# Attention layers, then an mLSTM and Hyena block with sixteen-expert mixture

A Trainium2 kernel in Tile, and a series of changes to it. Each change is traced through the code, then its result is given.

The kernel runs two attention layers on latent and context tokens, then a block that mixes mLSTM and Hyena convolution and ends in `moe`. In `moe`, 16 experts each take 64 gathered tokens, and their weights stream by DMA through a ring of 13 tiles of 2048 columns in the order of the list `srcs`. TensorE gathers tokens by one-hot matmuls, projects them, and scatters each expert's rows back, while VectorE and ScalarE move PSUM results to SBUF and apply the gates. Results accumulate in `x3`, which is normalised and sent to `out` after the last expert. Semaphores are generated from the recorded reads and writes of each tile, and a tile's slot passes to the next tile of its tag once its readers are done.

## The inputs

The reference program's inputs, by name, type and shape:

~~~text
x: float32 [1, 512, 1024]
c: float32 [1, 1024]
ctx: float32 [1, 256, 1024]
c_ctx: float32 [1024]
w_mod: float32 [2, 1024, 6144]
b_mod: float32 [2, 6144]
norm_g: float32 [2, 4, 1024]
w_in: float32 [2, 1024, 2304]
w_out: float32 [2, 1024, 1024]
w_mlp_in: float32 [2, 1024, 4096]
w_mlp_out: float32 [2, 4096, 1024]
qk_norm_a: float32 [1, 2, 64]
diff_lambda: float32 [1, 4, 64]
diff_subln: float32 [1, 128]
sink_c: float32 [1, 8]
rpb_d: float32 [1, 8, 15, 31]
c_2: float32 [1, 1024]
w_ada_2: float32 [1, 1024, 6144]
b_ada_2: float32 [1, 6144]
g_mix_2: float32 [1, 1024]
w_in_2: float32 [1, 1024, 3600]
b_in_2: float32 [1, 3600]
conv_qk_w_2: float32 [1, 3, 1024]
conv_qk_b_2: float32 [1, 1024]
mlstm_norm_g_2: float32 [1, 512]
conv_hy_w_2: float32 [1, 3, 1536]
conv_hy_b_2: float32 [1, 1536]
hy_w1_2: float32 [1, 33, 64]
hy_b1_2: float32 [1, 64]
hy_w2_2: float32 [1, 64, 64]
hy_b2_2: float32 [1, 64]
hy_w3_2: float32 [1, 64, 2048]
hy_freq_2: float32 [1, 64]
hy_deltas_2: float32 [1, 2048]
hy_bias_2: float32 [1, 2, 512]
hyena_norm_g_2: float32 [1, 512]
w_out_2: float32 [1, 1024, 1024]
g_ffn_2: float32 [1, 1024]
w_router_2: float32 [1, 1024, 16]
w_gate_2: float32 [1, 16, 1024, 2048]
w_up_2: float32 [1, 16, 1024, 2048]
w_down_2: float32 [1, 16, 2048, 1024]
g_final_2: float32 [1024]
~~~

## The kernel

This version passes the check below. Parts that the changes do not touch are left out, as marked.

~~~python
from contextlib import ExitStack
import concourse.bass as bass
import concourse.tile as tile
from concourse import mybir
F32 = mybir.dt.float32
R32 = mybir.dt.float32r
BF16 = mybir.dt.bfloat16
AF = mybir.ActivationFunctionType
OP = mybir.AluOpType
AX = mybir.AxisListType.X
PSUM = bass.MemoryType.PSUM
DRAM = bass.MemoryType.DRAM
D = 1024
NX, NCX = 4, 2
EPS = 1e-6
class Net:
    def __init__(self, tc, T, es):
        self.tc, self.nc, self.T, self.es = tc, tc.nc, T, es
        self.pes = None
        self.bg = []
        nc = self.nc
        def pool(name, bufs=1, **k):
            return es.enter_context(tc.tile_pool(name=name, bufs=bufs, **k))
# ... lines 24 to 28 left out
        for n, b in (("raw", 3), ("whl", 5)):
            setattr(self, n, self.wes.enter_context(tc.tile_pool(name=n, bufs=b, reuse_waits="tile")))
        c = self.cpool
        self.ident = c.tile([128, 128], F32, name="ident")
        nc.sync.dma_start(self.ident, T["ident"])
        self.identr = c.tile([128, 128], R32, name="identr")
        nc.vector.tensor_copy(self.identr, self.ident)
        self.negh = c.tile([128, 16], F32, name="negh")
        nc.vector.memset(self.negh, -0.5)
        self.pick = c.tile([128, 34], F32, name="pick")
# ... lines 39 to 45 left out
    def psum_at(self, phase):
        if self.pes is not None:
            self.pes.close()
        self.pes = ExitStack()
        self.psum = self.pes.enter_context(
            self.tc.tile_pool(name=f"psum{phase}", bufs=1, space=PSUM, reuse_waits="tile"))
        self.ntp = 3 if phase[:3] == "att" else 2
    def sc(self, shape=(128, 512), dt=F32):
        return self.psum.tile(list(shape), dt, name="sc", tag="sc", bufs=3)
    def mm(self, shape=(128, 512), dt=F32):
        return self.psum.tile(list(shape), dt, name="mm", tag="mm", bufs=2)
    def tp(self, shape=(128, 512), dt=F32):
        return self.psum.tile(list(shape), dt, name="tp", tag="tp", bufs=self.ntp)
    def big(self, shape=(128, 1024), dt=F32):
        return self.psum.tile(list(shape), dt, name="big", tag="big", bufs=2)
    def split(self, hi, lo, src, scale=None):
        nc = self.nc
        if scale is None:
            nc.scalar.copy(hi, src)
            nc.vector.tensor_tensor(lo, src, hi, OP.subtract)
        else:
            nc.scalar.activation(hi, src, AF.Copy, scale=scale)
            nc.vector.scalar_tensor_tensor(lo, src, scale, hi, OP.mult, OP.subtract)
    def load_w(self, src, k0, nk, c0, w):
        t = self.raw.tile([128, nk, w], F32, name="wraw", tag="wraw")
        self.nc.sync.dma_start(
            t, src[k0 * 128:(k0 + nk) * 128, c0:c0 + w].rearrange("(k p) n -> p k n", p=128))
        return t
    def sub_w(self, view, a, b):
        hi = self.whl.tile([128, a, b], R32, name="whi", tag="whi")
        lo = self.whl.tile([128, a, b], R32, name="wlo", tag="wlo")
        self.split(hi, lo, view)
        return hi, lo
    def weights(self, src, nk, c0, w):
        out = []
        step = min(nk, 2048 // w)
        for k0 in range(0, nk, step):
            t = self.load_w(src, k0, step, c0, w)
            s = min(step, 1024 // w)
            for a in range(0, step, s):
                hi, lo = self.sub_w(t[:, a:a + s, :], s, w)
                out += [(hi[:, i, :], lo[:, i, :]) for i in range(s)]
        return out
    def mm3(self, out, lhs, rhs, first, last):
        mm = self.nc.tensor.matmul
        mm(out, lhs[0], rhs[0], start=first, stop=False)
        mm(out, lhs[0], rhs[1], start=False, stop=False)
        mm(out, lhs[1], rhs[0], start=False, stop=last)
    def rstd(self, ss, n, width=1):
        nc = self.nc
        v = self.tmp.tile([128, width], F32, name="rsv", tag="rsv", bufs=3)
        r = self.tmp.tile([128, width], F32, name="rsr", tag="rsr", bufs=4)
        nc.vector.tensor_scalar(v, ss, 1.0 / n, EPS, op0=OP.mult, op1=OP.add)
        nc.gpsimd.tensor_tensor(r, v, self.negh[:, :width], OP.pow)
        return r
    def sumsq(self, src, n):
        ss = self.tmp.tile([128, 1], F32, name="ss", tag="ss", bufs=4)
        j = self.junk.tile([128, n], BF16, name="junk", tag="junk", bufs=1)
        self.nc.scalar.activation(j, src, AF.Square, accum_out=ss)
        return ss
    def vec_cols(self, vecs, silu, name):
        nc = self.nc
        sv = self.cpool.tile([128, 8, 32], F32, name=f"sv{name}")
        nc.vector.memset(sv, 0.0)
        st = self.cpool.tile([128, 2, 8], F32, name=f"st{name}")
        for i, v in enumerate(vecs):
            nc.sync.dma_start(st[:, i, :], v.rearrange("(k p) -> p k", p=128))
            if silu:
                th = self.cpool.tile([128, 8], F32, name=f"th{name}{i}")
# ... lines 115 to 120 left out
    def mod_steps(self, sv, w, b, gains, rows_dram, rounds):
        nc = self.nc
        nv = rows_dram.shape[0]
        for r in rounds:
# ... lines 125 to 127 left out
            for k in range(8):
                t = self.raw.tile([128, 2048], F32, name="wraw", tag="wraw")
# ... lines 130 to 137 left out
    def mod_scaled(self, sv, w, b, gains, rows_dram, rounds):
        nc = self.nc
        nv = rows_dram.shape[0]
        for r in rounds:
# ... lines 142 to 144 left out
            for j in range(4):
                acc = [self.rp.tile([128, 512], F32, name="moda", tag=f"rp{1 + m}", bufs=1) for m in range(nv)]
# ... lines 147 to 163 left out
    def mod_first(self, pool, big, sv, w, b, gains, rows_dram):
# ... lines 165 to 167 left out
        bg = [pool.tile([128, 512], F32, name=f"modb{i}", tag="ev", bufs=2) for i in range(2)]
# ... lines 169 to 176 left out
        ws = [big.tile([128, 2048], F32, name="mod0", tag="mod0", bufs=5) for _ in range(8)]
# ... lines 178 to 193 left out
    def mod_bias(self, b, gains, r):
        nc = self.nc
        c = slice(r * 2048, (r + 1) * 2048)
        bg = self.tmp.tile([64, 2, 32], F32, name="modb", tag="modb", bufs=1)
# ... lines 198 to 206 left out
    def mod_rows(self, ps, bg, rows_dram, c):
        nc = self.nc
        nv = rows_dram.shape[0]
        rows = self.tmp.tile([128, 512], F32, name="rows", tag="rows", bufs=1)
# ... lines 211 to 213 left out
        y = self.tmp.tile([64, nv, 32], F32, name="mody", tag="mody", bufs=1)
# ... lines 215 to 218 left out
    def tick(self, n):
        for _ in range(n):
            while self.bg:
                if next(self.bg[0], self) is not self:
                    break
                self.bg.pop(0)
    def spread(self, pool, row, v, name, tag):
        G = pool.tile([128, D], F32, name=name, tag=tag, bufs=1)
        self.nc.sync.dma_start(G, row[v * D:(v + 1) * D].partition_broadcast(128))
        return G
    def shift(self, row, v):
        B = self.tmp.tile([128, 8], F32, name="shift", tag="shift", bufs=4)
        self.nc.sync.dma_start(B, row[v * D:(v + 1) * D].rearrange("(k p) -> p k", p=128))
        return B
    def norm_T(self, srcs, vs, A, B, hT, t0, small=False, fast=False):
        nc = self.nc
        n = len(srcs)
# ... lines 236 to 255 left out
def block1_mods(net):
    nc, T = net.nc, net.T
    sv = net.vec_cols([T["c"][0], T["c_ctx"]], True, "x")
    return [Mods(net, sv, T["w_mod"][l], T["b_mod"][l], dict(zip((1, 2, 4, 5), [T["norm_g"][l, i] for i in range(4)])),
                 2, l) for l in range(2)]
def first_tokens(net):
    T = net.T
    return ([T["x"][0, t * 128:(t + 1) * 128, :] for t in range(NX)]
            + [T["ctx"][0, t * 128:(t + 1) * 128, :] for t in range(NCX)])
def block1(net, h, x_out, mods):
    nc, T, tc = net.nc, net.T, net.tc
    es = ExitStack()
    mp = es.enter_context(tc.tile_pool(name="modp", bufs=1))
    net.rp = es.enter_context(tc.tile_pool(name="ropep", bufs=1))
    rope = mp.tile([128, 3, 2, NX, 64], F32, name="rope")
    nc.sync.dma_start(rope[:, 0], T["rope"].rearrange("c (t p) d -> p c t d", p=128))
    gqk = mp.tile([128, 2, 64], F32, name="gqk")
    nc.sync.dma_start(gqk, T["qk_norm_a"][0].partition_broadcast(128))
    gsw = mp.tile([128, 2, 64], F32, name="gsw")
# ... lines 275 to 285 left out
    for l in range(2):
        last = l == 1
        dst = []
        for t in range(NX + NCX):
            if last:
                dst.append(x_out[t * 128:(t + 1) * 128, :] if t < NX else None)
            else:
                dst.append(net.dram.tile([128, D], F32, name=f"xo{l}_{t}"))
# ... lines 294 to 298 left out
class Mods:
    def __init__(self, net, sv, w, b, gains, nv, name):
        self.net, self.a = net, (sv, w, b, gains)
        self.row = net.dram.tile([nv, 6 * D], F32, name=f"modrow{name}")
    def steps(self, rounds):
        return self.net.mod_steps(*self.a, self.row, rounds)
    def first(self, pool, big):
        return self.net.mod_first(pool, big, *self.a, self.row)
    def scaled(self, rounds):
        return self.net.mod_scaled(*self.a, self.row, rounds)
def open_h(net, name, n):
    p = net.tc.tile_pool(name=f"h{name}", bufs=1, side="right", reuse_waits="tile")
    q = p.__enter__()
    return p, [q.tile([128, 8, n * 128], R32, name=f"hT{i}") for i in range(2)]
def first_norm(net, row, modulate):
    srcs = first_tokens(net)
    with net.tc.tile_pool(name="first", bufs=1, reuse_waits="tile") as p:
        net.junk = p
        xs = [p.tile([128, D], F32, name="xt", tag="xt", bufs=6) for _ in srcs]
        def load(a, b):
            for xt, src in zip(xs[a:b], srcs[a:b]):
                net.nc.sync.dma_start(xt, src)
# ... lines 321 to 323 left out
        for t0 in range(0, len(srcs), 2):
            if t0 % NX == 0:
                A, B = net.spread(p, row[t0 // NX], 1, "mrow", "mrow0"), net.shift(row[t0 // NX], 0)
# ... lines 327 to 331 left out
def layer(net, l, last, h, mods, rope, srcs, dst, bg, nrow):
# ... lines 333 to 335 left out
    NT = NX + NCX
    W_IN, W_OUT = T["w_in"][l], T["w_out"][l]
    les = ExitStack()
    mrow = mods.row
    qpool = tc.tile_pool(name=f"qkv{l}", bufs=1, reuse_waits="tile")
    qp = qpool.__enter__()
    qkv = qp.tile([128, NT, 2304], F32, name="qkv")
# ... lines 343 to 357 left out
    apool = tc.tile_pool(name=f"att{l}", bufs=1, side="right", reuse_waits="tile")
# ... lines 359 to 376 left out
    fpool = tc.tile_pool(name=f"ffn{l}", bufs=1, reuse_waits="tile")
    fp = net.junk = fpool.__enter__()
    acc = fp.tile([128, nq, D], F32, name="acc")
    nm = 1 if last else 2
    G = [net.spread(fp, mrow[m], 2, "mrow", f"mrow{m}") for m in range(nm)]
    sq = net.tmp.tile([128, 2, 6], F32, name="sq6", tag="sq6", bufs=1)
    for h in range(2):
        c = slice(h * 512, (h + 1) * 512)
        ws = net.weights(W_OUT, 8, h * 512, 512)
        for t in range(nq):
# ... lines 387 to 391 left out
            j = fp.tile([128, D], BF16, name="junk", tag="junk", bufs=1)[:, :512]
            nc.scalar.activation(j, p, AF.Square, accum_out=sq[:, h, t:t + 1])
    mid = {}
    for t0 in (0, 2) if last else (0, 2, 4):
        n = 2
        if t0 in (0, NX):
            A, B = net.spread(fp, mrow[t0 // NX], 4, "mrow", "mrow2"), net.shift(mrow[t0 // NX], 3)
        xs = [fp.tile([128, D], F32, name="xt", tag="xt", bufs=8) for _ in range(n)]
        for i, xt in enumerate(xs):
# ... lines 401 to 406 left out
            d = net.dram.tile([128, D], F32, name=f"mid{l}_{t}")
# ... lines 408 to 410 left out
    NF = 16
# ... lines 412 to 415 left out
    def up(g):
        w1 = net.load_w(W1, 0, 8, g * 256, 256)
        hid[g] = []
        for f in range(2):
# ... lines 420 to 425 left out
            r = fp.tile([128, ntok], F32, name="relu", tag="relu", bufs=1)
            hh = fp.tile([128, ntok], R32, name="hh", tag="xt", bufs=8)
            hl = fp.tile([128, ntok], R32, name="hl", tag="xt", bufs=8)
# ... lines 429 to 432 left out
            hid[g].append((hh, hl))
    def down(gs, after=None):
        ws, hs = [], []
        for g in gs:
            w2 = net.load_w(W2, 2 * g, 2, 0, D)
            ws += [net.sub_w(w2[:, f:f + 1, :], 1, D) for f in range(2)]
            hs += hid.pop(g)
        n = len(hs)
        for t in range(nq):
            s = slice(t * 128, (t + 1) * 128)
            for h in range(2):
                c = slice(h * 512, (h + 1) * 512)
                p = net.mm()
                for f in range(n):
                    net.mm3(p, (hs[f][0][:, s], hs[f][1][:, s]),
                            (ws[f][0][:, 0, c], ws[f][1][:, 0, c]), f == 0, f == n - 1)
                if gs[0] == 0:
                    nc.vector.tensor_copy(acc[:, t, c], p)
                else:
                    nc.vector.tensor_tensor(acc[:, t, c], acc[:, t, c], p, OP.add)
            if after is not None:
                after(t)
    R = {}
    def close(t):
# ... lines 457 to 460 left out
        if t % 2 == 0:
            xp = R["x"] = net.raw.tile([128, 2, D], F32, name="wraw", tag="wraw")
# ... lines 463 to 485 left out
def rotate(net, out, src, n, tab, t):
    nc = net.nc
    q = src.rearrange("p (h d) -> p h d", d=64)
    t1 = net.rp.tile([128, n, 64], F32, name="rp1", tag="rp1", bufs=1)
    t2 = net.rp.tile([128, n, 64], F32, name="rp2", tag="rp2", bufs=1)
    C = tab[:, 0, t:t + 1, :].to_broadcast([128, n, 64])
# ... lines 492 to 495 left out
    for b in range(2):
        S = s5[:, :, b, :].unsqueeze(1).to_broadcast([128, n, 2, 16])
        nc.vector.tensor_tensor(t5[:, :, :, b, :], q5[:, :, :, 1 - b, :], S, OP.mult)
    nc.vector.tensor_tensor(out.rearrange("p (h d) -> p h d", d=64), t1, t2, OP.add)
def head_norm(net, p, n):
    nc = net.nc
    sq = net.rp.tile([128, n, 64], F32, name="rp1", tag="rp1", bufs=1)
    ss = net.tmp.tile([128, n], F32, name="hss", tag="hss", bufs=2)
# ... lines 504 to 507 left out
    qn = net.rp.tile([128, n, 64], F32, name="qn", tag="qn", bufs=1)
# ... lines 509 to 539 left out
KT = [4, 5, 0, 1, 2, 3]
def key_stack(net, qkv, c0, n):
    nc = net.nc
    kss = []
    for h in range(n):
        ks = net.ap.tile([128, 6, 2, 64], R32, name="ks", tag="ks", bufs=2)
# ... lines 546 to 549 left out
    def rest():
        st = net.ap.tile([128, n, 768], R32, name="kst", tag=f"kst{n}", bufs=1)
# ... lines 552 to 560 left out
def once(f):
    r = []
    def g():
        if not r:
            r.append(f())
        return r[0]
    return g
def queries(net, qkv, nt, c0, scale=0.125):
    nc = net.nc
    qqs = []
    for h in range(2):
        qq = net.ap.tile([128, nt, 2, 64], F32, name="qq", tag="qq", bufs=2)
# ... lines 573 to 575 left out
    def rest():
        qh = net.ap.tile([128, 2, nt * 128], R32, name="qh", tag="qh", bufs=2)
        ql = net.ap.tile([128, 2, nt * 128], R32, name="ql", tag="ql", bufs=2)
# ... lines 579 to 588 left out
def scores(net, q, t, ksts, loc, masks, tabs, sums, consts, floor=None):
# ... lines 590 to 599 left out
    for h in range(2):
        P = probs(net)
# ... lines 602 to 620 left out
def soft_consts(net):
    c = net.ap.tile([128, 2], F32, name="zt")
    net.nc.vector.memset(c[:, 0:1], 0.0)
    net.nc.vector.memset(c[:, 1:2], 3.0e38)
    return [c[:, 0:1], c[:, 1:2]]
def cols(net, n, name):
    return net.tmp.tile([128, n], F32, name=name, tag=name, bufs=8)
def probs(net):
    net.iP += 1
    if net.iP % 3:
        return net.whl.tile([128, 768], F32, name="P", tag=("whi", "wlo")[net.iP % 3 - 1])
    return net.ap.tile([128, 768], F32, name="P", tag="P", bufs=net.nP)
def evac(net, out, src):
    net.n_evac += 1
    if net.n_evac % net.evac_mod:
        net.nc.scalar.copy(out, src)
    else:
        net.nc.vector.tensor_copy(out, src)
def turned(net, parts):
    nc = net.nc
    p = net.tp((128, len(parts) * 128))
    for i, a in enumerate(parts):
        nc.tensor.transpose(p[:, i * 128:(i + 1) * 128], a, net.ident)
    pt = net.ap.tile([128, len(parts) * 128], F32, name="pt", tag="pt", bufs=3)
    evac(net, pt, p)
    return pt
# ... lines 647 to 659 left out
def finish(net, o, n, rs, out):
    nc = net.nc
    ot = net.ap.tile([128, n * 128], F32, name="ot", tag="ot", bufs=2)
    nc.scalar.copy(ot, o)
    f = net.mm((128, n, 2, 64))
    for j in range(n):
        nc.tensor.transpose(f[:, j].rearrange("p a d -> p (a d)"), ot[:, j * 128:(j + 1) * 128], net.ident)
    nc.vector.tensor_tensor(out.rearrange("p (a j d) -> p j a d", a=2, j=n), f,
                            rs.rearrange("p (a j) -> p j a", a=2).unsqueeze(3).to_broadcast([128, n, 2, 64]),
                            OP.mult)
def pipeline(net, units, ahead, every):
    pend = []
    for i, (front, back) in enumerate(units):
        net.tick(((i + 1) * every) // 100 - (i * every) // 100)
        pend.append((back, front()))
        if len(pend) > ahead:
            b, st = pend.pop(0)
            b(st)
    for b, st in pend:
        b(st)
# ... lines 680 to 701 left out
def even_attention(net, qkv, rope):
    nc, T = net.nc, net.T
    lam0 = 0.2
    lp = net.ap.tile([128, 4, 64], F32, name="lp")
    nc.sync.dma_start(lp, T["diff_lambda"][0].partition_broadcast(128))
    le = net.ap.tile([128, 2], F32, name="le")
# ... lines 708 to 711 left out
    nlam = net.ap.tile([128, 1], F32, name="nlam")
    nc.vector.tensor_tensor(nlam, le[:, 1:2], le[:, 0:1], OP.subtract)
    nc.vector.tensor_scalar(nlam, nlam, -lam0, None, op0=OP.add)
    gs = net.ap.tile([128, 128], F32, name="gs")
# ... lines 716 to 718 left out
    def soft(q, t, ksts, sums):
        return scores(net, q, t, ksts, (256, 512) if t < NX else None, [], None, sums, consts)[0]
    def unit_a(i, t, q, ks):
        g = i // 2
        def front():
            sums = cols(net, 2, "sums")
            return soft(q, t, [ks[:, 0, :]] * 2, sums), sums
        def back(st):
            Ps, sums = st
            nc.vector.reciprocal(sums, sums)
            net.evac_mod = 3
            pair_out(net, Ps, KT if t < NX else KT[:2], [640 + 64 * g] * 2, qkv, sums,
                     qkv[:, t, i * 128:i * 128 + 128])
        return front, back
    def unit_b(i, t, q, ks):
# ... lines 734 to 737 left out
        def front():
            sums = cols(net, 2, "sums")
            P = soft(q, t, [ks[:, j, :] for j in range(2)], sums)
            r = cols(net, 2, "rec")
            nc.vector.reciprocal(r, sums)
            nc.vector.scalar_tensor_tensor(r[:, 1:2], r[:, 1:2], nlam, sums[:, 0:1], OP.mult, OP.mult)
            nc.vector.scalar_tensor_tensor(P[0][:, :n], P[1][:, :n], r[:, 1:2], P[0][:, :n],
                                           OP.mult, OP.add)
            return P[0], r
        def back(st):
# ... lines 748 to 757 left out
            ot = net.ap.tile([128, 256], F32, name="ot", tag="ot", bufs=2)
            nc.scalar.activation(ot[:, :128], o, AF.Copy, scale=r[:, 0:1])
            ss = net.tmp.tile([128, 1], F32, name="ss", tag="ss", bufs=4)
# ... lines 761 to 765 left out
    def prep(n):
        if n < 4:
            if n % 2 == 0:
                ks[n] = once(key_stack(net, qkv, 512 + 32 * n, 1))
            else:
                ks[n] = ks[n - 1]
            return ks[n], queries(net, qkv, NX + NCX, 128 * n, -0.125)
        return key_stack(net, qkv, 1280 + 128 * (n - 4), 2), queries(net, qkv, NX + NCX, 256 + 128 * n, -0.125)
    def unit(n, t, cur):
        return unit_a(n, t, cur[1], cur[0]) if n < 4 else unit_b(n - 4, t, cur[1], cur[0])
    pipeline(net, mixed(prep, unit, NX + NCX), net.ahead, 50)
def odd_attention(net, qkv, rope):
    nc, T = net.nc, net.T
    identb = net.ap.tile([128, 128], BF16, name="identb")
    nc.vector.tensor_copy(identb, net.ident)
    wm = net.rp.tile([128, 2, 128], F32, name="wm", tag="rp1", bufs=1)
    nc.sync.dma_start(wm, T["wmask"])
    wmb = net.ap.tile([128, 2, 128], BF16, name="wmb")
    nc.vector.tensor_copy(wmb, wm)
    consts = soft_consts(net) + [identb]
    sink = net.ap.tile([128, 8], F32, name="sink")
    nc.sync.dma_start(sink, T["sink_c"][0].partition_broadcast(128))
    nsink = net.ap.tile([128, 8], F32, name="nsink")
    nc.vector.tensor_scalar(nsink, sink, -1.0, None, op0=OP.mult)
    cm = net.ap.tile([128, 64], F32, name="cm")
    nc.sync.dma_start(cm, T["cmask"])
    rt = net.rp.tile([120, 128], F32, name="rt", tag="rp2", bufs=1)
    nc.vector.memset(rt, 0.0)
    nc.sync.dma_start(rt[:, 48:79], T["rpb_d"][0].rearrange("h r c -> (h r) c"))
    rd = net.dram.tile([64, 120, 128], F32, name="rpb_rows")
# ... lines 796 to 803 left out
        def front():
            sums = cols(net, 2, "sums")
            Ps, nms = scores(net, q, t, [kst[:, 0, :]] * 2, (256 + 128 * lo, n), masks, None, sums, consts,
                             nsink[:, hs])
            e = cols(net, 2, "es")
            nc.vector.tensor_tensor(e, nms, sink[:, hs], OP.add)
            nc.scalar.activation(e, e, AF.Exp)
            nc.vector.tensor_tensor(sums, sums, e, OP.add)
            return Ps, sums
        def back(st):
            Ps, sums = st
            nc.vector.reciprocal(sums, sums)
            net.evac_mod = 3
            pair_out(net, Ps, kts, [640 + 64 * g] * 2, qkv, sums, qkv[:, t, i * 128:i * 128 + 128])
        return front, back
    def bias(h):
        tb = net.ap.tile([128, 14, 64], F32, name="tb", tag="tb", bufs=4)
        for a in range(2):
            src = bass.AP(tensor=rd.tensor, offset=rd.offset + (h * 15 + 1 - a) * 128 + 63,
                          ap=[[120 * 128 - 1, 64], [128, 14], [1, 64]])
            nc.sync.dma_start(tb[64 * a:64 * a + 64], src)
        nc.vector.scalar_tensor_tensor(tb, tb, -1.0, cm.unsqueeze(1).to_broadcast([128, 14, 64]),
                                       OP.mult, OP.add)
        return tb
    def unit_d(i, t, q, ks, tb):
        c = 768 + 128 * i
        def front():
            sums = cols(net, 2, "sums")
            tabs = [b[:, 6 - 2 * t:14 - 2 * t, :].rearrange("p a b -> p (a b)") for b in tb]
            return scores(net, q, t, [ks[:, j, :] for j in range(2)], (256, 512), [], tabs, sums, consts)[0], sums
        def back(st):
            Ps, sums = st
            nc.vector.reciprocal(sums, sums)
            net.evac_mod = 3
            pair_out(net, Ps, KT, [1792 + 128 * i, 1856 + 128 * i], qkv, sums, qkv[:, t, c:c + 128])
# ... lines 839 to 850 left out
    def unit(n, t, cur):
        return unit_c(n, t, cur[1], cur[0]) if n < 4 else unit_d(n - 4, t, cur[1], cur[0], cur[2])
# ... lines 853 to 875 left out
NXT = 4
HD = 128
def dft_tables(net, T, pool):
    nc = net.nc
    d = {}
    for n, k, w in (("f", 2, 512), ("i", 4, 256)):
        t = net.raw.tile([128, k, 2, w], F32, name="wraw", tag="wraw")
        nc.sync.dma_start(t, T["dft_" + n].rearrange("(k p) s n -> p k s n", p=128))
        for s in range(2):
            hl = [pool.tile([128, k, w], R32, name=f"dft_{n}{s}{i}") for i in range(2)]
# ... lines 886 to 888 left out
def sine(net, pool, p, b, fr, out):
    nc = net.nc
    n = p.shape[0]
    v = pool.tile([128, 512], F32, name="sv", tag="s0", bufs=1)[:n]
    k = pool.tile([128, 512], F32, name="sk", tag="s1", bufs=1)[:n]
# ... lines 894 to 901 left out
def hyena_spectra(net, T, start, norm):
    nc, tc = net.nc, net.tc
    K = net.dram.tile([2, 4, 2, 128, 512], F32, name="hy_spectra")
    with tc.tile_pool(name="hyf", bufs=1, reuse_waits="tile") as p:
        def filter_in(o):
            c = slice(o * 1024, (o + 1) * 1024)
            t = net.raw.tile([128, 2048], F32, name="wraw", tag="wraw")
            w3, dl = t[:, :1024], t[:, 1024:]
            for j in range(2):
                nc.sync.dma_start(w3[64 * j:64 * j + 64], T["hy_w3_2"][0, :, c])
            nc.sync.dma_start(dl, T["hy_deltas_2"][0, c].partition_broadcast(128))
            return w3, dl
        zT = p.tile([33, 512], F32, name="zT", tag="h2", bufs=1)
        nc.sync.dma_start(zT, T["hy_z"])
        w1 = p.tile([33, 64], F32, name="w1")
        nc.sync.dma_start(w1, T["hy_w1_2"][0])
        w2 = p.tile([64, 2, 64], F32, name="w2")
        cc = p.tile([128, 3], F32, name="cc")
# ... lines 920 to 923 left out
        tcol = p.tile([128, 4], F32, name="tcol")
        nc.sync.dma_start(tcol, T["hy_t"])
        t = net.raw.tile([128, 4, 2, 256], F32, name="wraw", tag="wraw")
        nc.sync.dma_start(t, T["dft_k"].rearrange("(k p) s n -> p k s n", p=128))
        skip = [p.tile([1, 512], F32, name="skip")]
# ... lines 929 to 931 left out
        h1 = p.tile([64, 512], F32, name="h1")
# ... lines 933 to 935 left out
        h2 = [p.tile([128, 512], R32, name=f"h2{i}") for i in range(2)]
        ps = net.mm()
        nc.tensor.matmul(ps, w2.rearrange("k j n -> k (j n)"), h1, start=True, stop=True)
        h2f = p.tile([128, 512], F32, name="h2f", tag="h2", bufs=1)
# ... lines 940 to 942 left out
        for s in range(2):
            hl = [p.tile([128, 4, 256], R32, name=f"dft_k{s}{i}") for i in range(2)]
# ... lines 945 to 947 left out
        def filters(o):
            w3, dl = o_in[o]
            nc.scalar.activation(dl, dl, AF.Abs)
            w3s = p.tile([128, 1024], R32, name="w3s", tag="w3s", bufs=1)
# ... lines 952 to 955 left out
            for t in range(4):
                if t % 2 == 0:
                    for x in hl:
                        x.append([net.whl.tile([128, 2, 512], R32, name=n, tag=n) for n in ("whi", "wlo")])
                hh = []
                for i in range(2):
# ... lines 962 to 965 left out
                    e = p.tile([128, 512], F32, name="e", tag=f"e{i}", bufs=2)
                    nc.scalar.activation(e, dl[:, i * 512:(i + 1) * 512], AF.Exp, scale=tcol[:, t:t + 1])
                    nc.vector.scalar_tensor_tensor(e, e, 0.05, ps, OP.add, OP.mult)
                    hh.append(e)
                for i, op in enumerate((OP.add, OP.subtract)):
                    s = p.tile([128, 512], F32, name="s", tag=f"s{i}", bufs=1)
# ... lines 972 to 975 left out
                    nc.scalar.copy(x[0][:, t % 2, :], s)
                    nc.gpsimd.tensor_tensor(x[1][:, t % 2, :], s, x[0][:, t % 2, :], OP.subtract)
        def spectra(o):
            for i in range(2):
                for s in range(2):
                    ps = []
                    for par in range(2):
                        q = net.mm() if par == 0 else net.big((128, 512))
                        for t in range(2):
                            lhs = [x[:, 2 * par + t, i * 128:(i + 1) * 128] for x in tabs[s]]
                            net.mm3(q, lhs, [r[:, t, :] for r in hls[o][s][par]], t == 0, t == 1)
                        ps.append(q)
                    ev = p.tile([128, 512], F32, name="ev", tag="ev", bufs=2)
                    nc.scalar.activation(ev, ps[0], AF.Copy, scale=1.0 / 1024)
                    for j, sg in enumerate((1.0, -1.0)):
                        k = p.tile([128, 512], F32, name="k", tag="k", bufs=3)
# ... lines 992 to 997 left out
        skip.append(p.tile([1, 512], F32, name="skip1", tag="h2", bufs=1))
# ... lines 999 to 1003 left out
def short_conv(net, pool, p, b, w, cb, turned=False):
    nc = net.nc
    u = pool.tile([128, 514], F32, name="cu", tag="cu", bufs=2)
    y = pool.tile([128, 512], F32, name="cy", tag="cy", bufs=2)
# ... lines 1008 to 1020 left out
def block2_mods(net):
    nc, T = net.nc, net.T
    sv = net.vec_cols([T["c_2"][0]], False, "y")
    return Mods(net, sv, T["w_ada_2"][0], T["b_ada_2"][0], {1: T["g_mix_2"][0], 4: T["g_ffn_2"][0]}, 1, 2)
def block2(net, x_tiles, h, K, out, mods, dbg=None):
# ... lines 1026 to 1028 left out
    W = T["w_in_2"][0]
    mp = es.enter_context(tc.tile_pool(name="modp2", bufs=1))
    ch = net.raw.tile([100, 128], F32, name="wraw", tag="wraw")
# ... lines 1032 to 1044 left out
    ccol = mp.tile([128, 100], F32, name="ccol2")
    nc.vector.tensor_copy(ccol, pb)
    def col(n, i):
        return ccol[:, place[n] + i:place[n] + i + 1]
    mrow = mods.row[0]
    mx = es.enter_context(tc.tile_pool(name="mixed2", bufs=1, reuse_waits="tile"))
    mixed = mx.tile([128, 4, 512], F32, name="mixed2")
    hes = ExitStack()
    hy = hes.enter_context(tc.tile_pool(name="hyin", bufs=1, reuse_waits="tile"))
    def hT_at(k, t):
        s = slice(t * 128, (t + 1) * 128)
        return hT[0][:, k, s], hT[1][:, k, s]
    ml_ = tc.tile_pool(name="mlstm", bufs=1, side="right", reuse_waits="tile")
    ml = ml_.__enter__()
    gn = ml.tile([128, 512], F32, name="gn", tag="qk00", bufs=1)
    nc.sync.dma_start(gn, T["mlstm_norm_g_2"][0].partition_broadcast(128))
    nc.vector.tensor_scalar(gn, gn, 0.5, None, op0=OP.mult)
    vo = ml.tile([128, 4, 4, HD + 1], F32, name="vones")
    nc.gpsimd.memset(vo[:, :, :, HD:HD + 1], 1.0)
    og = ml.tile([128, 4, 512], F32, name="og")
    for a in range(2):
        bvo = ml.tile([128, 512], F32, name="bvo", tag="cy", bufs=2)
# ... lines 1067 to 1081 left out
    def head(h):
        qk = []
        for a in range(2):
# ... lines 1085 to 1090 left out
            th = ml.tile([128, 512], F32, name="th", tag="th", bufs=1)
            nc.scalar.activation(th, y, AF.Tanh, scale=0.5)
            nc.vector.scalar_tensor_tensor(y, th, 1.0, y, OP.add, OP.mult)
            hl = [ml.tile([128, 512], R32, name="qk", tag=f"qk{a}{i}", bufs=1) for i in range(2)]
# ... lines 1095 to 1097 left out
    xs = [hy.tile([128, 4, 512], F32, name=f"x{i}") for i in range(2)]
    z = [hy.tile([128, 4, 512], R32, name=f"z{i}") for i in range(2)]
    def hx(a):
        ws = net.weights(W, 8, 2064 + 512 * a, 512)
        for b in range(4):
# ... lines 1103 to 1116 left out
            r = ml.tile([128, 2, 128], F32, name="xr", tag="xr", bufs=1)
            nc.scalar.copy(r, q[:, 2:4])
            y = xs[0] if a == 0 else ml.tile([128, 4, 128], F32, name="xz", tag="th", bufs=1)
# ... lines 1120 to 1131 left out
    with tc.tile_pool(name="hyc", bufs=1, side="right", reuse_waits="tile") as hc:
        d = dft_tables(net, T, hc)
        gh = hc.tile([128, 512], F32, name="gh")
# ... lines 1135 to 1141 left out
    rp_ = tc.tile_pool(name="x3", bufs=1, side="right", reuse_waits="tile")
    rp = rp_.__enter__()
    x3 = rp.tile([128, 4, D], F32, name="x3")
    hf = rp.tile([128, 4, D], F32, name="hf")
    wr = rp.tile([128, 8, NE], F32, name="wr")
    with tc.tile_pool(name="oproj2", bufs=1, side="right", reuse_waits="tile") as op:
        net.junk = op
        mT = [op.tile([128, 8, 512], R32, name=n) for n in ("mThi", "mTlo")]
        G1 = net.spread(op, mrow, 2, "G1", "G1")
        A, B = net.spread(rp, mrow, 4, "A2b", "rowA"), net.spread(rp, mrow, 3, "B2b", "rowB")
# ... lines 1152 to 1164 left out
        for h in range(2):
            c = slice(h * 512, (h + 1) * 512)
            ws = net.weights(T["w_out_2"][0], 8, h * 512, 512)
            for t in range(4):
# ... lines 1169 to 1172 left out
                y = op.tile([128, 512], F32, name="oy", tag="oy", bufs=2)
# ... lines 1174 to 1184 left out
                hT = rp.tile([128, 8, 128], F32, name="hfT", tag="hfT", bufs=2)
# ... lines 1186 to 1192 left out
NE, CAP, FF = 16, 64, 2048
RING = 13
def moe(net, rp, x3, hf, pl, mrow, out):
    nc, T, tc = net.nc, net.T, net.tc
    ring_ = tc.tile_pool(name="ring", bufs=RING, reuse_waits="tile")
    ring = ring_.__enter__()
    mo_ = tc.tile_pool(name="moe", bufs=1, side="right", reuse_waits="tile")
    mo = net.junk = mo_.__enter__()
    iota = mo.tile([128, CAP], F32, name="iota")
    nc.sync.dma_start(iota, T["iota"].partition_broadcast(128))
    tri = mo.tile([128, 3, 128], F32, name="tri")
    nc.sync.dma_start(tri, T["tri"])
    srcs = []
    for e in range(NE):
        for w in (T["w_gate_2"], T["w_up_2"]):
            srcs += [w[0, e, k * 128:(k + 1) * 128, :] for k in range(8)]
        wd = T["w_down_2"][0, e]
        if e < NE - 1:
            srcs += [wd[f * 256:(f + 1) * 256, :].rearrange("(a p) n -> p a n", p=128) for f in range(8)]
        else:
            srcs += [wd[g * 512:(g + 1) * 512, h * 512:(h + 1) * 512].rearrange("(a p) n -> p a n", p=128)
                     for h in range(2) for g in range(4)]
    tiles = []
    def load():
        src = srcs[len(tiles)]
        t = ring.tile([128, 2048], F32, name="mw", tag="mw")
        nc.sync.dma_start(t.rearrange("p (a n) -> p a n", n=src.shape[-1]) if len(src.shape) == 3 else t, src)
        tiles.append(t)
    used = [0]
    def weight():
        while len(tiles) <= used[0]:
            load()
        used[0] += 1
        return tiles[used[0] - 1]
    for _ in range(RING):
        load()
    a = mo.tile([128, 4, NE], F32, name="aff")
    m = cols(net, 4, "rm")
    nc.vector.tensor_reduce(m, pl, AX, OP.max)
    nc.vector.tensor_tensor(a, pl, m.unsqueeze(2).to_broadcast([128, 4, NE]), OP.subtract)
# ... lines 1233 to 1239 left out
    aT = [mo.tile([NE, 512], F32, name=f"aT{i}") for i in range(2)]
    nc.vector.tensor_copy(aT[0], pa.rearrange("p a b -> p (a b)"))
    vals = mo.tile([NE, 8], F32, name="vals")
# ... lines 1243 to 1250 left out
    mk = mo.tile([128, 4, NE], F32, name="mk")
# ... lines 1252 to 1259 left out
    def onehot(e, n, tag, bufs):
        o = mo.tile([128, 4, n * CAP], F32, name="oh", tag=tag, bufs=bufs)
        sh = [128, 4, n, CAP]
        nc.vector.tensor_tensor(o.rearrange("p t (e c) -> p t e c", c=CAP),
                                iota.unsqueeze(1).unsqueeze(1).to_broadcast(sh),
                                mk[:, :, e:e + n].unsqueeze(3).to_broadcast(sh), OP.is_equal)
        return o
    def gather(x, oh, ks, s):
        for k in ks:
            p = net.tp((128, s.stop - s.start))
            for t in range(4):
                nc.tensor.matmul(p, hf[:, t, k * 128:(k + 1) * 128], oh[:, t, s], start=(t == 0), stop=(t == 3))
            evac(net, x[:, k, s], p)
    def xs_tile():
        return mo.tile([128, 8, 4 * CAP], F32, name="xsT", tag="xsT", bufs=2)
    def combine(es):
        o = mo.tile([128, 4, 2 * CAP], F32, name="oh", tag="ohp", bufs=1)
        sh = [128, 4, CAP]
        for i, e in enumerate(es):
            v = o[:, :, i * CAP:(i + 1) * CAP]
            nc.vector.tensor_tensor(v, iota.unsqueeze(1).to_broadcast(sh),
                                    mk[:, :, e].unsqueeze(2).to_broadcast(sh), OP.is_equal)
            nc.vector.tensor_tensor(v, v, a[:, :, e].unsqueeze(2).to_broadcast(sh), OP.mult)
        q = net.tp((128, 512))
        for t in range(4):
            nc.tensor.transpose(q[:, t * 128:(t + 1) * 128], o[:, t, :], net.ident)
        ohT = mo.tile([128, 512], F32, name="ohT", tag="ohT", bufs=2)
        nc.scalar.copy(ohT, q)
        return ohT
    def add(t, h, n):
        c = slice(h * 512, (h + 1) * 512)
        p = net.mm()
        nc.tensor.matmul(p, ohT[:n, t * 128:(t + 1) * 128], yp[:n, c], start=True, stop=True)
        nc.vector.tensor_tensor(x3[:, t, c], x3[:, t, c], p, OP.add)
    xn, oh = xs_tile(), onehot(0, 1, "ohg", 1)
    G2 = net.spread(rp, mrow, 5, "G2b", "rowA")
    gf = rp.tile([128, D], F32, name="gf", tag="rowB", bufs=1)
    nc.sync.dma_start(gf, T["g_final_2"].partition_broadcast(128))
    for e in range(NE):
        if e % 4 == 0:
            xc = xn
        xs = xc[:, :, (e % 4) * CAP:(e % 4 + 1) * CAP]
        ps = []
        for i in range(2):
            p = net.big((128, 2, 512))
            for k in range(8):
                if (e, i) == (0, 0):
                    gather(xc, oh, [k], slice(0, CAP))
                t = weight()
                for b in range(2):
                    for h in range(2):
# ... lines 1311 to 1314 left out
        th = rp.tile([128, 2, 512], F32, name="th", tag="hfT", bufs=2)
        hid = rp.tile([128, 2, 512], F32, name="hid", tag="hfT", bufs=2)
        nc.scalar.activation(th, ps[0], AF.Tanh, scale=0.5)
        nc.vector.scalar_tensor_tensor(th, th, 1.0, ps[0], OP.add, OP.mult)
        nc.vector.tensor_tensor(hid, th, ps[1], OP.mult)
        if e == 0:
            oh = onehot(0, 4, "ohg", 1)
            gather(xc, oh, range(8), slice(CAP, 4 * CAP))
        elif e < NE - 4 + 1 and e % 4 != 0:
            if e % 4 == 1:
                xn, oh = xs_tile(), onehot(e + 3, 4, "ohg", 1)
            gather(xn, oh, [range(0, 3), range(3, 6), range(6, 8)][e % 4 - 1], slice(0, 4 * CAP))
        hT = mo.tile([128, 8, 128], F32, name="hT", tag="hT", bufs=1)
        for b in range(2):
            q = net.tp((128, 4, 128))
            for c in range(4):
                nc.tensor.transpose(q[:, c, :], hid[:, b, c * 128:(c + 1) * 128], net.ident)
            nc.scalar.copy(hT[:, 4 * b:4 * b + 4, :], q)
        def down(out, f, w, first, last):
            b, h0, c = f // 8, (f // 4) % 2, f % 4
            nc.tensor.matmul(out, hT[:, 4 * b + c, 64 * h0:64 * h0 + 64], w, start=first, stop=last)
        if e == NE - 1:
            break
        pd = net.mm()
        for f2 in range(8):
            t = weight()
            for f in (2 * f2, 2 * f2 + 1):
                for h in range(2):
                    col = (f % 2) * 1024 + h * 512
                    down(pd[64 * h:64 * h + 64, :], f, t[:, col:col + 512], f == 0, f == 15)
        par = e % 2
        if par == 0:
            yp = mo.tile([128, D], F32, name="yp", tag="yp", bufs=1)
            ohT = combine((e, e + 1))
        for h in range(2):
            nc.vector.tensor_tensor(yp[64 * par:64 * par + 64, h * 512:(h + 1) * 512],
                                    pd[64 * h:64 * h + 64, :], G2[64 * h:64 * h + 64, h * 512:(h + 1) * 512],
                                    OP.mult)
        if par == 1 or e == NE - 2:
            for t in range(4):
                for h in range(2):
                    add(t, h, 64 + 64 * par)
    yp = mo.tile([128, D], F32, name="yp", tag="yp", bufs=1)
    ohT = combine((e, e))
    sq = mo.tile([128, 2, 4], F32, name="sq")
    junk = mo.tile([128, 512], BF16, name="junk", tag="junk", bufs=1)
    for h in range(2):
        c = slice(h * 512, (h + 1) * 512)
        pd = net.mm()
        for g in range(4):
            t = weight()
            for i in range(4):
                r = slice(64 * (i % 2), 64 * (i % 2) + 64)
                down(pd[r], 4 * g + i, t[:, i * 512:(i + 1) * 512], 4 * g + i < 2, 4 * g + i > 13)
        nc.vector.tensor_tensor(yp[:, c], pd, G2[:, c], OP.mult)
        for t in range(4):
            add(t, h, 128)
            nc.scalar.activation(junk, x3[:, t, c], AF.Square, accum_out=sq[:, h, t:t + 1])
            if h == 0:
                nc.gpsimd.tensor_tensor(x3[:, t, c], x3[:, t, c], gf[:, c], OP.mult)
                continue
            q = cols(net, 1, "sq1")
            nc.vector.tensor_tensor(q, sq[:, 0, t:t + 1], sq[:, 1, t:t + 1], OP.add)
            r = net.rstd(q, D)
            nc.scalar.activation(x3[:, t, 0:512], x3[:, t, 0:512], AF.Copy, scale=r)
            nc.vector.scalar_tensor_tensor(x3[:, t, c], x3[:, t, c], r, gf[:, c], OP.mult, OP.mult)
            nc.sync.dma_start(out[t * 128:(t + 1) * 128, :], x3[:, t, :])
    for p in (mo_, ring_):
        p.__exit__(None, None, None)
def mlstm_gates(net, ml, T, hT, W):
# ... lines 1385 to 1387 left out
    for k in range(8):
        net.mm3(pw, ws[k], (hT[0][:, k, :], hT[1][:, k, :]), k == 0, k == 7)
    bg = ml.tile([32, 1], F32, name="bg")
    nc.sync.dma_start(bg, T["b_in_2"][0, 2048:2080].unsqueeze(1))
    gw = ml.tile([32, 512], F32, name="gw", tag="th", bufs=1)
    nc.scalar.activation(gw, pw, AF.Identity, bias=bg)
    p = net.tp((128, 4, 32))
    for t in range(4):
        nc.tensor.transpose(p[:, t, :], gw[:, t * 128:(t + 1) * 128], net.ident[:32, :32])
    gt = ml.tile([128, 4, 16], F32, name="gt")
    nc.vector.tensor_copy(gt, p[:, :, :16])
    g5 = gt.rearrange("p c (d f h) -> p c d f h", d=2, f=2)
    def small(n, w=32):
        return ml.tile([128, w], F32, name=n)
# ... lines 1402 to 1416 left out
    lf = ml.tile([128, 4, 64], F32, name="glf")
    ep = ml.tile([128, 4, 64], F32, name="gep")
    nc.gpsimd.memset(lf, 0.0)
    nc.gpsimd.memset(ep, 0.0)
    def packed(x):
        return x.rearrange("p c (d h) -> p c d h", d=2)[:, :, :, 0:4]
    lf4, ep4 = packed(lf), packed(ep)
    nc.vector.scalar_tensor_tensor(lf4, q.rearrange("p (c d h) -> p c d h", c=4, d=2), -2.0, f4, OP.mult, OP.add)
    tri = ml.tile([128, 3, 128], F32, name="tri", tag="th", bufs=1)
# ... lines 1426 to 1431 left out
    bl = ml.tile([128, 2, 4, 4], F32, name="gbl")
    tot = ml.tile([128, 2, 4, 4], F32, name="gtot")
    nc.scalar.copy(bl, pc)
    nc.scalar.copy(tot, pt)
    a = ml.tile([128, 2, 4, 4, 4], F32, name="ga")
# ... lines 1437 to 1448 left out
    NEGF = -3.0e38
    R = [ml.tile([64, 4, 192], F32, name=f"gR{i}", tag="cu", bufs=2) for i in range(2)]
# ... lines 1451 to 1460 left out
    gT = ml.tile([64, 4], F32, name="gT")
# ... lines 1462 to 1468 left out
    Mt = ml.tile([64, 512], F32, name="gM")
    M = Mt.rearrange("p (c n) -> p c n", c=4)
    nc.vector.tensor_copy(M[0:32], R[i][0:32, :, 64:192])
    nc.vector.tensor_copy(M[32:64], R[i][32:64, :, 0:128])
    cr = ml.tile([64, 4], F32, name="gcr")
# ... lines 1474 to 1484 left out
    em = ml.tile([128, 2, 4, 4], F32, name="gem")
# ... lines 1486 to 1488 left out
    msk = ml.tile([128, 2, 128], F32, name="gmask")
    nc.sync.dma_start(msk, T["trimask"])
    return dict(a=a, M=Mt, em=em, mask=msk)
def mlstm_head(net, ml, h, qk, vo, og, g, mixed):
# ... lines 1493 to 1495 left out
    for d in range(2):
# ... lines 1497 to 1499 left out
        for cs in range(4):
            Dt = ml.tile([128, 512], F32, name="Dt", tag=f"Dt{d}", bufs=4)
# ... lines 1502 to 1516 left out
    for ct in range(4):
# ... lines 1518 to 1529 left out
        y = ml.tile([128, HD], F32, name="my", tag="my", bufs=2)
        nc.scalar.activation(y, po[:, 0, 0:HD], AF.Copy, scale=r[:, 0:1])
        nc.vector.scalar_tensor_tensor(y, po[:, 1, 0:HD], r[:, 1:2], y, OP.mult, OP.add)
        ss = net.tmp.tile([128, 1], F32, name="ss", tag="ss", bufs=4)
        j = ml.tile([128, HD], F32, name="mj", tag="mj", bufs=2)
# ... lines 1535 to 1538 left out
def long_conv(net, hc, d, K, z, x, o, gh):
    nc = net.nc
    acc = [net.big((128, 2, 512)) for _ in range(2)]
    def forward(i):
        kk = hc.tile([128, 2, 512], F32, name="kk", tag="kk", bufs=3)
# ... lines 1544 to 1549 left out
        hl = [hc.tile([128, 2, 512], R32, name="yhl", tag=f"yhl{j}", bufs=2) for j in range(2)]
        for s, op in ((0, OP.add), (1, OP.subtract)):
            a = hc.tile([128, 512], F32, name="ya", tag="ya", bufs=2)
            b = hc.tile([128, 512], F32, name="yb", tag="yb", bufs=2)
# ... lines 1554 to 1558 left out
    def inverse(i, hl):
        for s in range(2):
            for t in range(2):
                net.mm3(acc[s][:, t, :], [c[:, i, t * 128:(t + 1) * 128] for c in d["i", s]], [y[:, s] for y in hl],
                        i == 0, i == 3)
# ... lines 1564 to 1570 left out
    for t in range(2):
        pq = [acc[s][:, t, :] for s in range(2)]
        if o == 0:
            for s in range(2):
                y = hc.tile([128, 512], F32, name="hz", tag="hz", bufs=2)
                w = hc.tile([128, 512], F32, name="hw", tag="hw", bufs=2)
# ... lines 1577 to 1581 left out
        w = hc.tile([128, 512], F32, name="hw", tag="hw", bufs=2)
        nc.scalar.copy(w, pq[1])
        for s, op in ((0, OP.add), (1, OP.subtract)):
            xx = x[:, 2 * s + t, :]
            y = hc.tile([128, 512], F32, name="hz", tag="hz", bufs=2)
            nc.vector.tensor_tensor(y, pq[0], w, op)
            nc.vector.tensor_tensor(y, y, xx, OP.mult)
            sq = hc.tile([128, 4, 128], F32, name="hsq", tag="hsq", bufs=2)
# ... lines 1590 to 1628 left out
def network(tc, T, out):
    with ExitStack() as es:
        net = Net(tc, T, es)
        m1 = block1_mods(net)
        big = tc.tile_pool(name="mod0", bufs=1, side="right", reuse_waits="tile")
        def norm(rest):
            def modulate():
                for _ in rest:
                    pass
                big.__exit__(None, None, None)
            return first_norm(net, m1[0].row, modulate)
        K, h = hyena_spectra(net, T, lambda p: m1[0].first(p, big.__enter__()), norm)
        x2 = net.dram.tile([512, D], F32, name="x2")
# ... lines 1642 to 1646 left out
_INS = ["x", "c", "ctx", "c_ctx", "w_mod", "b_mod", "norm_g", "w_in", "w_out", "w_mlp_in", "w_mlp_out",
# ... lines 1648 to 1651 left out
def kernel(**inputs):
# ... lines 1653 to 1659 left out
    for name, a in given.items():
        a = _np.ascontiguousarray(a)
        arrays[f"in_{name}_dram"] = a
        T[name] = nc.dram_tensor(f"in_{name}_dram", a.shape, mybir.dt.from_np(a.dtype), kind="ExternalInput").ap()
    out = nc.dram_tensor("out_0_dram", (1, 512, D), F32, kind="ExternalOutput").ap()
# ... lines 1665 to 1669 left out
~~~

## The check

Each version is built for the chip and then run in the instruction-level simulator with its race detector on. The run must end, and the outputs must be finite and agree with the reference within bounds. A version can fail by a data race (a PSUM bank conflict among them), a semaphore race, a deadlock, NaN or inf, wrong values, a read of memory that it has not written, or a refusal by the build. The simulator fills memory that was never written with NaN and refuses most reads of bytes that still belong to an earlier tile. Tile gives a tile its slot at its first write; tiles of one tag take their slots in the order in which the code first writes them, while other ready work may be reordered; a deadlock over slots is found when the kernel is built.

## Change 1, to the kernel above

~~~diff
--- before.py
+++ after.py
@@ -1338,10 +1338,13 @@
         pd = net.mm()
         for f2 in range(8):
             t = weight()
-            for f in (2 * f2, 2 * f2 + 1):
+            for a2 in range(2):
+                f = 2 * f2 + a2
+                b, h0, c = f // 8, (f // 4) % 2, f % 4
                 for h in range(2):
-                    col = (f % 2) * 1024 + h * 512
-                    down(pd[64 * h:64 * h + 64, :], f, t[:, col:col + 512], f == 0, f == 15)
+                    nc.tensor.matmul(pd[64 * h:64 * h + 64, :], hT[:, 4 * b + c, 64 * h0:64 * h0 + 64],
+                                     t[:, a2 * 1024 + h * 512:a2 * 1024 + (h + 1) * 512],
+                                     start=(f == 0), stop=(f == 15))
         par = e % 2
         if par == 0:
             yp = mo.tile([128, D], F32, name="yp", tag="yp", bufs=1)
~~~

For the experts before the last, the change writes the `down` matmul inline in the `f2` loop, with `a2` choosing the half of the weight tile. Two things are to be checked: whether the `hT` and `t` slices and the `start`/`stop` flags equal those of `down` for every `f` and `h`, and whether the names bound in the loop leave intact those that `combine` and `add` read.

`down` computes `b, h0, c = f // 8, (f // 4) % 2, f % 4` and multiplies `hT[:, 4 * b + c, 64 * h0:64 * h0 + 64]` by the slice it is given. The new lines compute the same three values from `f = 2 * f2 + a2`, so `f` still runs from 0 to 15 in order. The old column was `(f % 2) * 1024 + h * 512`. As `2 * f2` is even, `f % 2` is `a2`, and the new slice starts at the same column and is 512 wide. For `f` = 13 and `h` = 0 both forms give chunk 5, token columns 64:128 and weights from column 1024. The flags remain `f == 0` and `f == 15` for each half of `pd`.

The loop binds `a2`, `f`, `b`, `h0`, `c` and `h` in `moe`. `combine` reads `iota`, `mk` and `a`; the loop variable is `a2`, so `a` remains the affinity tile. `add` binds its own `c` and reads `ohT`, `yp` and `x3`. `down` keeps local `b`, `h0` and `c` and is defined before the `break`, so the last expert still reaches it. The matmuls are the same, in the same order.

Verdict: it passes the check.

Result: the version passed the check.

## Change 2, on top of change 1

~~~diff
--- before.py
+++ after.py
@@ -1206,12 +1206,8 @@
     for e in range(NE):
         for w in (T["w_gate_2"], T["w_up_2"]):
             srcs += [w[0, e, k * 128:(k + 1) * 128, :] for k in range(8)]
-        wd = T["w_down_2"][0, e]
-        if e < NE - 1:
-            srcs += [wd[f * 256:(f + 1) * 256, :].rearrange("(a p) n -> p a n", p=128) for f in range(8)]
-        else:
-            srcs += [wd[g * 512:(g + 1) * 512, h * 512:(h + 1) * 512].rearrange("(a p) n -> p a n", p=128)
-                     for h in range(2) for g in range(4)]
+        srcs += [T["w_down_2"][0, e, f * 256:(f + 1) * 256, :].rearrange("(a p) n -> p a n", p=128)
+                 for f in range(8)]
     tiles = []
     def load():
         src = srcs[len(tiles)]
@@ -1272,26 +1268,18 @@
             evac(net, x[:, k, s], p)
     def xs_tile():
         return mo.tile([128, 8, 4 * CAP], F32, name="xsT", tag="xsT", bufs=2)
-    def combine(es):
-        o = mo.tile([128, 4, 2 * CAP], F32, name="oh", tag="ohp", bufs=1)
-        sh = [128, 4, CAP]
-        for i, e in enumerate(es):
-            v = o[:, :, i * CAP:(i + 1) * CAP]
-            nc.vector.tensor_tensor(v, iota.unsqueeze(1).to_broadcast(sh),
-                                    mk[:, :, e].unsqueeze(2).to_broadcast(sh), OP.is_equal)
-            nc.vector.tensor_tensor(v, v, a[:, :, e].unsqueeze(2).to_broadcast(sh), OP.mult)
+    def combine(e):
+        o = onehot(e, 2, "ohp", 1)
+        o4 = o.rearrange("p t (e c) -> p t e c", c=CAP)
+        nc.vector.tensor_tensor(o4, o4, a[:, :, e:e + 2].unsqueeze(3).to_broadcast([128, 4, 2, CAP]), OP.mult)
         q = net.tp((128, 512))
         for t in range(4):
             nc.tensor.transpose(q[:, t * 128:(t + 1) * 128], o[:, t, :], net.ident)
         ohT = mo.tile([128, 512], F32, name="ohT", tag="ohT", bufs=2)
         nc.scalar.copy(ohT, q)
         return ohT
-    def add(t, h, n):
-        c = slice(h * 512, (h + 1) * 512)
-        p = net.mm()
-        nc.tensor.matmul(p, ohT[:n, t * 128:(t + 1) * 128], yp[:n, c], start=True, stop=True)
-        nc.vector.tensor_tensor(x3[:, t, c], x3[:, t, c], p, OP.add)
-    xn, oh = xs_tile(), onehot(0, 1, "ohg", 1)
+    xn, oh = xs_tile(), onehot(0, 4, "ohg", 1)
+    gather(xn, oh, range(8), slice(0, CAP))
     G2 = net.spread(rp, mrow, 5, "G2b", "rowA")
     gf = rp.tile([128, D], F32, name="gf", tag="rowB", bufs=1)
     nc.sync.dma_start(gf, T["g_final_2"].partition_broadcast(128))
@@ -1300,11 +1288,9 @@
             xc = xn
         xs = xc[:, :, (e % 4) * CAP:(e % 4 + 1) * CAP]
         ps = []
-        for i in range(2):
+        for _ in range(2):
             p = net.big((128, 2, 512))
             for k in range(8):
-                if (e, i) == (0, 0):
-                    gather(xc, oh, [k], slice(0, CAP))
                 t = weight()
                 for b in range(2):
                     for h in range(2):
@@ -1318,7 +1304,6 @@
         nc.vector.scalar_tensor_tensor(th, th, 1.0, ps[0], OP.add, OP.mult)
         nc.vector.tensor_tensor(hid, th, ps[1], OP.mult)
         if e == 0:
-            oh = onehot(0, 4, "ohg", 1)
             gather(xc, oh, range(8), slice(CAP, 4 * CAP))
         elif e < NE - 4 + 1 and e % 4 != 0:
             if e % 4 == 1:
@@ -1330,11 +1315,6 @@
             for c in range(4):
                 nc.tensor.transpose(q[:, c, :], hid[:, b, c * 128:(c + 1) * 128], net.ident)
             nc.scalar.copy(hT[:, 4 * b:4 * b + 4, :], q)
-        def down(out, f, w, first, last):
-            b, h0, c = f // 8, (f // 4) % 2, f % 4
-            nc.tensor.matmul(out, hT[:, 4 * b + c, 64 * h0:64 * h0 + 64], w, start=first, stop=last)
-        if e == NE - 1:
-            break
         pd = net.mm()
         for f2 in range(8):
             t = weight()
@@ -1348,40 +1328,23 @@
         par = e % 2
         if par == 0:
             yp = mo.tile([128, D], F32, name="yp", tag="yp", bufs=1)
-            ohT = combine((e, e + 1))
+            ohT = combine(e)
         for h in range(2):
             nc.vector.tensor_tensor(yp[64 * par:64 * par + 64, h * 512:(h + 1) * 512],
                                     pd[64 * h:64 * h + 64, :], G2[64 * h:64 * h + 64, h * 512:(h + 1) * 512],
                                     OP.mult)
-        if par == 1 or e == NE - 2:
-            for t in range(4):
-                for h in range(2):
-                    add(t, h, 64 + 64 * par)
-    yp = mo.tile([128, D], F32, name="yp", tag="yp", bufs=1)
-    ohT = combine((e, e))
-    sq = mo.tile([128, 2, 4], F32, name="sq")
-    junk = mo.tile([128, 512], BF16, name="junk", tag="junk", bufs=1)
-    for h in range(2):
-        c = slice(h * 512, (h + 1) * 512)
-        pd = net.mm()
-        for g in range(4):
-            t = weight()
-            for i in range(4):
-                r = slice(64 * (i % 2), 64 * (i % 2) + 64)
-                down(pd[r], 4 * g + i, t[:, i * 512:(i + 1) * 512], 4 * g + i < 2, 4 * g + i > 13)
-        nc.vector.tensor_tensor(yp[:, c], pd, G2[:, c], OP.mult)
+        if par == 0:
+            continue
         for t in range(4):
-            add(t, h, 128)
-            nc.scalar.activation(junk, x3[:, t, c], AF.Square, accum_out=sq[:, h, t:t + 1])
-            if h == 0:
-                nc.gpsimd.tensor_tensor(x3[:, t, c], x3[:, t, c], gf[:, c], OP.mult)
-                continue
-            q = cols(net, 1, "sq1")
-            nc.vector.tensor_tensor(q, sq[:, 0, t:t + 1], sq[:, 1, t:t + 1], OP.add)
-            r = net.rstd(q, D)
-            nc.scalar.activation(x3[:, t, 0:512], x3[:, t, 0:512], AF.Copy, scale=r)
-            nc.vector.scalar_tensor_tensor(x3[:, t, c], x3[:, t, c], r, gf[:, c], OP.mult, OP.mult)
-            nc.sync.dma_start(out[t * 128:(t + 1) * 128, :], x3[:, t, :])
+            for h in range(2):
+                c = slice(h * 512, (h + 1) * 512)
+                p = net.mm()
+                nc.tensor.matmul(p, ohT[:, t * 128:(t + 1) * 128], yp[:, c], start=True, stop=True)
+                nc.vector.tensor_tensor(x3[:, t, c], x3[:, t, c], p, OP.add)
+            if e == NE - 1:
+                r = net.rstd(net.sumsq(x3[:, t, :], D), D)
+                nc.vector.scalar_tensor_tensor(x3[:, t, :], x3[:, t, :], r, gf, OP.mult, OP.mult)
+                nc.sync.dma_start(out[t * 128:(t + 1) * 128, :], x3[:, t, :])
     for p in (mo_, ring_):
         p.__exit__(None, None, None)
 def mlstm_gates(net, ml, T, hT, W):
~~~

The change gives all experts one down-projection path, combines experts in pairs, gathers expert 0's tokens before the loop and normalises each finished row block whole. Two things are to be checked: whether `srcs` lists the ring tiles in the order and layout in which `weight()` callers read them, and whether both halves of `yp` are written before the 128-row matmul reads them.

For each expert `srcs` holds 8 gate, 8 up and 8 down blocks. The loop calls `weight()` 16 times over `k`, then 8 times over `f2`, so all 24 match in order. Down block `f2` holds rows `256 * f2` to `256 * f2 + 255`, and `load` lays it out as two runs of 1024 columns. The slice at `a2 * 1024 + h * 512` is therefore row block `2 * f2 + a2`, half `h`, which is the matmul's `f` and `h`. Expert 15 now uses this loop too.

An even expert allocates `yp`, writes rows 0:64 in both column halves and ends at `continue`. The odd expert writes rows 64:128 of the same tile before the 8 matmuls that read `yp[:, c]`. Sixteen experts make 8 whole pairs. `combine(e)` scales columns by `a[:, :, e:e + 2]`, so rows of `ohT` pair with rows of `yp`. Recorded accesses order these writes before the reads.

The first `oh` covers four experts: columns 0:64 serve the early gather and 64:256 the one at `e == 0`. At expert 15 both halves of `x3[:, t, :]` are added before `sumsq` reads them.

Verdict: it passes the check.

Result: the version passed the check.

## Change 3, on top of change 2

~~~diff
--- before.py
+++ after.py
@@ -1206,8 +1206,12 @@
     for e in range(NE):
         for w in (T["w_gate_2"], T["w_up_2"]):
             srcs += [w[0, e, k * 128:(k + 1) * 128, :] for k in range(8)]
-        srcs += [T["w_down_2"][0, e, f * 256:(f + 1) * 256, :].rearrange("(a p) n -> p a n", p=128)
-                 for f in range(8)]
+        wd = T["w_down_2"][0, e]
+        if e < NE - 1:
+            srcs += [wd[f * 256:(f + 1) * 256, :].rearrange("(a p) n -> p a n", p=128) for f in range(8)]
+        else:
+            srcs += [wd[g * 512:(g + 1) * 512, h * 512:(h + 1) * 512].rearrange("(a p) n -> p a n", p=128)
+                     for h in range(2) for g in range(4)]
     tiles = []
     def load():
         src = srcs[len(tiles)]
~~~

The change makes the last expert's entries in `srcs` blocks of 512 rows by 512 columns, while other experts keep blocks of 256 full rows. Two things are to be checked: whether `load` fills all 2048 columns of each `mw` tile for both block shapes, and whether the columns of `t` that the `pd` matmuls read hold the rows and output half they expect for every expert.

`load` views the tile with `n=src.shape[-1]`. A block of 256 full rows becomes 2 runs of 1024 columns, and a block of 512 rows by 512 columns becomes 4 runs of 512. Both fill 2048 columns, and expert 15 still supplies 8 blocks for its 8 calls over `f2`, so every read column was loaded.

The matmuls read `t[:, a2 * 1024 + h * 512:a2 * 1024 + (h + 1) * 512]`, which is run `2 * a2 + h` of a tile cut in 512s. Experts 0 to 14 find there row block `2 * f2 + a2`, half `h`. For expert 15, tile `f2` is block `g = f2 % 4` of half `f2 // 4`, so run `2 * a2 + h` is row block `4 * g + 2 * a2 + h`, always of half `f2 // 4`.

At `f2` = 0, `a2` = 0, `h` = 1 the matmul wants row block 0, right half, and gets row block 1, left half. Of 32 slices only two agree: `f2` = 0, `a2` = 0, `h` = 0, and `f2` = 7, `a2` = 1, `h` = 1. Expert 15 multiplies its hidden values by the wrong weights, and `x3` receives finite but wrong rows.

Verdict: it gives wrong values.

Result: the version gave wrong values.

~~~text
output 0 (1, 512, 1024): relative error 4.705e-01 (under 2e-2 is asked for); farthest at (0, 146, 102): -153.666748046875 for 135.4409942626953
~~~

## Change 4, to the kernel above

~~~diff
--- before.py
+++ after.py
@@ -1206,12 +1206,8 @@
     for e in range(NE):
         for w in (T["w_gate_2"], T["w_up_2"]):
             srcs += [w[0, e, k * 128:(k + 1) * 128, :] for k in range(8)]
-        wd = T["w_down_2"][0, e]
-        if e < NE - 1:
-            srcs += [wd[f * 256:(f + 1) * 256, :].rearrange("(a p) n -> p a n", p=128) for f in range(8)]
-        else:
-            srcs += [wd[g * 512:(g + 1) * 512, h * 512:(h + 1) * 512].rearrange("(a p) n -> p a n", p=128)
-                     for h in range(2) for g in range(4)]
+        srcs += [T["w_down_2"][0, e, f * 256:(f + 1) * 256, :].rearrange("(a p) n -> p a n", p=128)
+                 for f in range(8)]
     tiles = []
     def load():
         src = srcs[len(tiles)]
~~~

The change loads the last expert's down-projection weights as blocks of 256 full rows, as for the other experts. Two things are to be checked: whether `srcs` still supplies one tile for each `weight()` call, and whether the slice `t[:, i * 512:(i + 1) * 512]` in the final loop holds row block `4 * g + i` and column half `h` of `w_down_2`.

The last expert takes 16 tiles in its projections, leaves the loop at `if e == NE - 1:`, and calls `weight()` for `h` in 2 and `g` in 4, which is 8 more. The new list comprehension also gives 8 down blocks per expert, so the count of 24 holds and no call goes without a tile.

The final loop's call number is `j = 4 * h + g`, and its tile now holds rows `256 * j` to `256 * j + 255`, laid out as two runs of 1024 columns. The slice `t[:, i * 512:(i + 1) * 512]` is then row block `2 * j + i // 2`, column half `i % 2`. `down(pd[r], 4 * g + i, ...)` pairs it with hidden block `4 * g + i`, and `yp[:, c]` takes the sum as half `h`.

At `h` = 0, `g` = 0, `i` = 1 the slice is row block 0, right half, where row block 1, left half, is wanted. Of 32 slices only `h` = 0, `g` = 0, `i` = 0 and `h` = 1, `g` = 3, `i` = 3 are the wanted ones. Every column is loaded, so nothing is unwritten; expert 15 adds finite but wrong values to `x3`, and these reach `out`.

Verdict: it gives wrong values.

Result: the version gave wrong values.

~~~text
output 0 (1, 512, 1024): relative error 4.740e-01 (under 2e-2 is asked for); farthest at (0, 37, 484): -175.3119354248047 for 100.89362335205078
~~~

## Change 5, on top of change 2

~~~diff
--- before.py
+++ after.py
@@ -1288,9 +1288,11 @@
             xc = xn
         xs = xc[:, :, (e % 4) * CAP:(e % 4 + 1) * CAP]
         ps = []
-        for _ in range(2):
+        for i in range(2):
             p = net.big((128, 2, 512))
             for k in range(8):
+                if (e, i) == (0, 0):
+                    gather(xc, oh, [k], slice(0, CAP))
                 t = weight()
                 for b in range(2):
                     for h in range(2):
~~~

The change adds a `gather` of columns `0:CAP` for each `k` in expert 0's first projection, keeping the one before the loop. Two things are to be checked: whether `oh` and `hf` still hold the values that these gathers need, and whether each write of `xc[:, k, 0:CAP]` is ordered against the matmuls that read it while the group in `p` is open.

`oh` comes from `onehot(0, 4, "ohg", 1)`, and its columns 0:64 belong to expert 0. The tag has one slot, and the next `ohg` tile is made at `e % 4 == 1`, after all of expert 0's code. `gather` reads `hf` and `oh` and writes neither, so each added call computes the same product of the same inputs as the call before the loop.

The added `gather(xc, oh, [k], slice(0, CAP))` stands before `weight()` and the matmuls of that `k`. Its `evac` rewrites `xc[:, k, 0:CAP]` with equal values. The recorded accesses put this write after the earlier copy and before those matmuls. Every wait points to earlier code, so none closes a circle. Each `tp` tile is evacuated within its own trip of `gather`, so its slot is free for a later one.

The gather's group starts in a `tp` tile, while the open projection group is in a `big` tile, and PSUM tiles are padded to whole banks. The Trainium skill, page "PSUM — Partial Sum Buffer", states that a matmul that starts a group clears written-bits only in the bank of its output. The partial sums in `p` survive.

Verdict: it passes the check.

Result: the version passed the check.
